# A change to a kernel

A Trainium2 kernel in raw Bass. Each change is traced through the code before it is run; then its result is given, and at the end why.

## The inputs

From the reference program:

~~~python
D_MODEL = 1024
BATCH = 1
SEQ = 256
DEPTH = 2
CTX_LEN = 256
GRID_W = 64
MLA_HEADS = 8
QK_NOPE_DIM = 64
QK_ROPE_DIM = 32
QK_HEAD_DIM = QK_NOPE_DIM + QK_ROPE_DIM
V_HEAD_DIM = 64
Q_LORA_RANK = 256
KV_LORA_RANK = 128
MLA_OUT = MLA_HEADS * V_HEAD_DIM
CONV_DIM = 512
CONV_K = 3
IN_SPLITS = [Q_LORA_RANK,
             Q_LORA_RANK + KV_LORA_RANK,
             Q_LORA_RANK + KV_LORA_RANK + QK_ROPE_DIM,
             Q_LORA_RANK + KV_LORA_RANK + QK_ROPE_DIM + CONV_DIM,
             Q_LORA_RANK + KV_LORA_RANK + QK_ROPE_DIM + 2 * CONV_DIM]
D_IN = Q_LORA_RANK + KV_LORA_RANK + QK_ROPE_DIM + 3 * CONV_DIM
KV_COL_START = Q_LORA_RANK
KV_COL_END = Q_LORA_RANK + KV_LORA_RANK + QK_ROPE_DIM
MIX_WIDTH = MLA_OUT + CONV_DIM
D_FF = 2816
N_MOD = 9
ROPE_BASE = 10000.0
EPS = 1e-6
Q_BLOCK = 128
ATTN_SCALE = 1.0 / math.sqrt(QK_HEAD_DIM)
DEPTH_2 = 1
D_MIX = D_MODEL
ML_HEADS = 4
ML_HEAD_DIM = 128
ML_WIDTH = ML_HEADS * ML_HEAD_DIM
HG_HEADS = 4
CONV_W = 3
def setup_inputs(seed=0):
    out = dict(first_inputs(seed))
    for name, value in second_inputs(seed + 1).items():
        if name != "x":
            out[name + "_2"] = value
    return out
def setup_inputs(seed=0):
    import zlib
    import numpy as np
    out = dict(_drawn_inputs(seed))
    spreads = {}
    factors = {'ctx': 3.245,
     'b_ada': 3.037,
     'q_norm_w': 8.0,
     'kv_norm_w': 8.0,
     'norm1_w_2': 2.976,
     'mlstm_norm_w_2': 14.704,
     'hgrn_lb_logits_2': 8.0,
     'hgrn_norm_w_2': 3.113,
     'norm2_w_2': 6.541}
    for name, (base, spread) in spreads.items():
        noise = np.random.default_rng([zlib.crc32(name.encode()), seed]).standard_normal(out[name].shape)
        drawn = base * np.exp(spread * noise) if base else spread * noise
        out[name] = __import__('jax').numpy.asarray(drawn.astype(out[name].dtype))
    for name, factor in factors.items():
        out[name] = (out[name] * factor).astype(out[name].dtype)
    return out
~~~

## The kernel

This version passes the check below. Parts that the changes do not touch are left out, as marked.

~~~python
from contextlib import ExitStack
import numpy as np
import concourse.bass as bass
from concourse import mybir
F32 = mybir.dt.float32
F32R = mybir.dt.float32r
U32 = mybir.dt.uint32
ACT = mybir.ActivationFunctionType
ALU = mybir.AluOpType
AX_X = mybir.AxisListType.X
P = 128
D = 1024
KC = D // P
CTX, LAT = 256, 256
T = CTX + LAT
FF = 2816
FC = FF // P
DEPTH = 2
N_MOD, N_MOD_2 = 9, 6
HEADS, NOPE, ROPE, VD = 8, 64, 32, 64
# ... lines 21 to 25 left out
EPS = 1e-6
SCALE = QK ** -0.5
UNIT = 2 * P
# ... lines 29 to 31 left out
N_SCALED = 3
MH = 4
MSCALE = P ** -0.5
# ... lines 35 to 49 left out
EARLY_CONSTS = 3 * P + 32 + 2 * LAT + 1
CONSTS, N_CONSTS = _columns(
# ... lines 52 to 54 left out
GROUPS = (KC, KC, FC - 2 * KC)
SIDES = {"ada0": N_MOD * D // UNIT, "ada1": N_MOD * D // UNIT, "mod": N_MOD_2 * D // UNIT}
# ... lines 57 to 60 left out
COLUMNS = [(name, j) for name, n in SIDES.items() for j in range(n * UNIT // P)
           if (name, j * P // UNIT) not in SIDE_UNITS]
# ... lines 63 to 68 left out
def sums_before(n):
    return sum(conditions(column) for column in COLUMNS[:n])
# ... lines 71 to 73 left out
    for name, first in (("10", 3), ("20", 2), ("11", 2)):
# ... lines 75 to 98 left out
AT = {unit: at for at, unit in enumerate(ORDER)}
# ... lines 100 to 120 left out
def build_program(nc, stream, sides_in, columns_in, cond_in, x_in, ctx2_in, params_in, consts_in, out, until=None):
    with ExitStack() as stack:
        def sb(name, shape):
            return stack.enter_context(nc.sbuf_tensor(name, shape, F32))
        raw = [sb(f"raw{s}", [P, KC, UNIT]) for s in range(RING)]
        x = sb("x", [P, KC, T])
        squares = sb("squares", [P, 4, T])
# ... lines 128 to 130 left out
        late = sb("late", [P, max(N_CONSTS - EARLY_CONSTS, 2 * D)])
        cond_rows = late[:, 0:2 * D].rearrange("p (c k) -> p c k", c=2)
        column_slots = sb("columns_raw", [P, COLUMN_RING, D])
        columns_raw = [column_slots[:, s, :] for s in range(COLUMN_RING)]
        cond = sb("cond", [P, KC, CENTRE + 32])
        mods = [sb(f"mod_{name}", [P, n * UNIT // P, 2]) for name, n in SIDES.items()]
# ... lines 137 to 143 stand in the diff
        shift_strip = sb("shift_strip", [P, KC, 34])
        w_hi = stack.enter_context(nc.sbuf_tensor("w_hi", [P, 2, KC, P], F32R))
        w_lo = stack.enter_context(nc.sbuf_tensor("w_lo", [P, 2, KC, P], F32R))
        with ExitStack() as shared:
            h_hi = shared.enter_context(nc.sbuf_tensor("h_hi", [P, KC, T], F32R))
            h_lo = shared.enter_context(nc.sbuf_tensor("h_lo", [P, KC, T], F32R))
# ... lines 150 to 153 left out
        bank = [stack.enter_context(nc.psum_tensor(f"bank{b}", [P, 512], F32)) for b in range(8)]
        sems = {}
        def sem(name):
            if name not in sems:
                sems[name] = stack.enter_context(nc.semaphore(name))
            return sems[name]
        def param(name, a=0, n=None):
            first, width = PARAMS[name]
            return params[:, first + a:first + a + (width - a if n is None else n)]
        def const(name, a=0, n=None, rows=P):
            first, width = CONSTS[name]
            held, first = (consts, first) if first < EARLY_CONSTS else (late, first - EARLY_CONSTS)
            return held[0:rows, first + a:first + a + (width - a if n is None else n)]
        ident, ones = const("ident"), const("ones")
# ... lines 168 to 173 left out
        column_done = sem("column_done")
# ... lines 175 to 179 left out
        x_updated = sem("x_updated")
        UPDATES = [f"{s}{i}" for i in range(DEPTH) for s in ("ffn1", "mix", "ffn2")]
        BANKED = UPDATES + ["mix_b", "ffn_b"]
        NORMS = [(f"norm{n + 1}{i}", 3 * i + n, CTX if i == DEPTH - 1 and n == 2 else 0)
# ... lines 184 to 186 left out
        NORM_AT = {name: n for n, (name, _, _) in enumerate(NORMS)}
        UPDATED = {name: updates for name, updates, _ in NORMS}
        START = {name: t0 for name, _, t0 in NORMS}
# ... lines 190 to 192 left out
        TURNED_BANK = (6, 7, 0, 1)
        SUM_BANK, SPREAD_BANK = 4, 5
        norm_rms, norm_rinv = small[:, 64:68], small[:, 68:72]
        ADDED = KC - 2
        square_sum = rinv
        norm_diag = rms
        def earlier(name, counts):
            return sum(1 for n, (other, _, t0) in enumerate(NORMS) if n < NORM_AT[name] and counts(other, t0))
        def modulated(name, t0):
            return not name.startswith("final")
# ... lines 203 to 209 stand in the diff
            return bank[6 if name == "norm10" else SUM_BANK]
        def raw_parts(name, kc=KC):
            return (1 if START[name] else 2) * kc + sum((1 if START[other] else 2) * KC for other in DELAYED[:DELAYED.index(name)])
# ... lines 213 to 216 left out
        areas = [((lambda kc: h_hi[:, kc, :]), (lambda kc: h_lo[:, kc, :])),
                 ((lambda kc: hidden_hi[:, TAIL + kc, :]), (lambda kc: hidden_lo[:, TAIL + kc, :]))]
        OPERAND_AREA = {"norm10": 1, "norm20": 0, "norm30": 0, "norm11": 1, "norm21": 0, "norm31": 0, "norm_a": 0}
        RAW_AREA = {"norm10": 0, "norm20": 1, "norm30": 1, "norm11": 0, "norm21": 1, "norm31": 1}
# ... lines 221 to 226 left out
        unit_bias = small[:, 76:84].rearrange("p (s c) -> p s c", s=2)
        delayed_bias = [[[unit_bias[:, sub, 2 * u + which:2 * u + which + 1] for which in range(2)] for sub in range(2)]
# ... lines 229 to 238 stand in the diff
            return KC * (UPDATES.index(update) if update in UPDATES else 3 * DEPTH + 1 + BANKED.index(update) - 3 * DEPTH)
        IN_BANK = (0, 1, 2, 3) + (6, 7, 2, 3) * 3
# ... lines 241 to 244 left out
        class Chain:
            def __init__(self, engine, name):
                self.engine, self.sem, self.n = engine, sem(name), 0
            def mark(self, instruction):
                self.n += 1
                instruction.then_inc(self.sem, 1)
                return self.n
            def wait(self, n):
                self.engine.wait_ge(self.sem, n)
            def link(self, instruction):
                self.wait(self.mark(instruction))
# ... lines 256 to 314 left out
        gate_h = column_slots.rearrange("p s (k t) -> p (s k) t", t=LAT)
# ... lines 316 to 323 left out
        border_squares = [arena[:, kc, 0:CTX] for kc in range(KC)]
        ctx_h = [arena[:, KC + kc, 0:CTX] for kc in range(KC)]
        ctx_rms, ctx_rinv, rms_row = arena[:, 2 * KC, 0:CTX], arena[:, 2 * KC + 1, 0:CTX], arena[0:1, 2 * KC + 2, 0:CTX]
# ... lines 327 to 343 left out
        def modulation(name, kc, which):
            if name in ("norm_a", "norm_b"):
                mod, j = mods[2], ("norm_a", "norm_b").index(name)
            else:
                mod, j = mods[int(name[5])], int(name[4]) - 1
            shift = KC * 3 * j + kc
            return scales[:, kc, which:which + 1], mod[:, shift, which:which + 1]
# ... lines 351 to 391 left out
        def _(pe):
# ... lines 393 to 399 left out
                    pe.wait_ge(sem("rms_ready"), At.norms)
# ... lines 401 to 467 left out
                pe.wait_ge(sem("square_added"), adds_before(name) + adds(name))
# ... lines 469 to 471 left out
                last.then_inc(sem("norm_summed"), 1)
                At.norms = n + 1
            def spread_scale(name):
                pe.wait_ge(sem("rinv_ready"), DELAYED.index(name) + 1)
                for tc in range((T - START[name]) // P):
                    last = nc.tensor.matmul(sum_bank(name)[:, tc * P:(tc + 1) * P], norm_rinv[:, tc:tc + 1].broadcast_to([P, P]),
                                            ident, start=True, stop=True, skip_group_check=True)
                last.then_inc(sem("rinv_spread"), 1)
                At.delayed = DELAYED.index(name) + 1
            def raw_unit(name, unit, accs, start, marks, at):
                n, t0, k = NORM_AT[name], START[name], DELAYED.index(name)
                hi, lo = normed(start, RAW_AREA[name])
# ... lines 484 to 521 left out
            def bias_sums(k, at):
# ... lines 523 to 525 left out
                for u in range(RAW_UNITS):
                    full_wait(pe, at + u)
                    for kc in range(KC):
                        g = 32 * (kc % 4)
                        last = nc.tensor.matmul(bank[BIAS_BANK][g:g + 32, 0:UNIT], shift_strip[:, kc, 2 - 2 * u:34 - 2 * u],
                                                raw[(at + u) % RING][:, kc, :],
                                                start=u == 0 and kc < 4, stop=u == 1 and kc >= 4, skip_group_check=True)
# ... lines 533 to 555 stand in the diff
                n, t0 = NORM_AT[name], START[name]
                pe.wait_ge(sem("side_done"), At.turned)
                for k, part in enumerate((square_sum, squares[:, 2, :], squares[:, 3, :])):
                    if k == 0:
                        pe.wait_ge(sem("square_added"), adds_before(name) + adds(name))
                    else:
                        pe.wait_ge(sem("square_ready"), KC * n + ADDED + k)
# ... lines 563 to 567 left out
                last.then_inc(sem("norm_summed"), 1)
                At.norms = n + 1
                pe.wait_ge(sem("diag_ready"), diags_before(name) + (T - t0) // P)
                nc.tensor.matmul(bank[SPREAD_BANK][:, 0:T - t0], ones, norm_diag[:, 0:T - t0], start=True, stop=True)\
                    .then_inc(sem("rinv_spread"), 1)
            def swiglu(name, norm, norm_after):
                f, t0 = FFNS.index(name), START[norm]
                operand = normed(t0, OPERAND_AREA[norm])
                def pair(p):
# ... lines 577 to 585 left out
                    if p == 0:
                        _, last = joint_product(accs, [operand] * 2, await_chunk)
# ... lines 588 to 597 left out
            def down(name, update, hidden_before, t0, norm_after):
                before = KC * BANKED.index(update)
                operand = (lambda kc: hidden_parts(name, kc)[0][:, t0:]), (lambda kc: hidden_parts(name, kc)[1][:, t0:])
                for j in range(4 * len(GROUPS)):
                    at = AT[f"down{name}", j]
                    g, pair_of_chunks = j % len(GROUPS), j // len(GROUPS)
                    full_wait(pe, at)
                    if name == "21" and j == CTX_SUM:
                        pe.wait_ge(sem("ctx_added"), KC - 1)
                        nc.tensor.matmul(bank[SUM_BANK][:, 0:CTX], ones, border_squares[0], start=True, stop=True)\
                            .then_inc(sem("ctx_summed"), 1)
# ... lines 609 to 621 stand in the diff
                    full_wait(pe, AT[name, j])
                    if j == 0 and await_chunk:
# ... lines 624 to 626 left out
                    if j == 3:
                        pe.wait_ge(x_updated, before_updates(update) + 2)
# ... lines 629 to 746 left out
            def projections():
                def await_chunk(part, kc):
                    pe.wait_ge(sem(part), h_before("norm_a") + kc + 1)
                full_wait(pe, AT["gate", 0])
                full_wait(pe, AT["in", 0])
                pe.wait_ge(sem("ctx_ready"), KC)
# ... lines 753 to 758 stand in the diff
                    if m >= 1:
                        pe.wait_ge(sem("value_moved"), m)
                    for c in range(4):
                        last = nc.tensor.transpose(bank[4][:, c * P:(c + 1) * P], squares[:, m % 2, c * P:(c + 1) * P], ident)
# ... lines 763 to 775 left out
            def hgrn():
# ... lines 777 to 809 left out
                def ctx_product(hd):
                    for d in range(2):
                        for c in range(2):
                            last = nc.tensor.matmul(bank[hd][:, c * LAT:(c + 1) * LAT], hg_ctx_keys[d][:, hd, c * P:(c + 1) * P],
                                                    hg_queries[d][:, hd, :], start=d == 0 and c == 0, stop=d == 1,
                                                    skip_group_check=True)
# ... lines 816 to 838 left out
            def mlstm():
                pe.wait_ge(sem("late_consts"), 16)
# ... lines 841 to 845 left out
                        last = nc.tensor.matmul(bank[2][:, at:at + MH], u_rows[d][:, c * P:(c + 1) * P], const("ident", 0, MH, rows=MH),
                                                start=True, stop=True)
                    for b in range(2):
                        at = 2 * 4 * MH + MH * (2 * d + b)
                        last = nc.tensor.matmul(bank[2][:, at:at + MH], floor_rows[d][:, b * P:(b + 1) * P], const("ident", 0, MH, rows=MH),
                                                start=True, stop=True)
# ... lines 852 to 876 left out
                for n in range(2 * MH):
# ... lines 878 to 885 left out
                    for b in range(2):
                        chunks = [c for c in range(4) if c < 2 or lat_valid(d, c - 2)[0] <= b * P < lat_valid(d, c - 2)[1]]
# ... lines 888 to 897 left out
            def conv_ffn():
# ... lines 899 to 905 left out
                                pe.wait_ge(sem("h_ready"), h_before("norm_b") + kc + 1)
# ... lines 907 to 911 left out
                pe.sem_inc(sem("up_moved"), 3)
# ... lines 913 to 916 left out
            pe.sem_inc(sem("pair_moved"), 3)
# ... lines 918 to 922 left out
            for i in range(DEPTH):
                swiglu(f"1{i}", f"norm1{i}", f"norm2{i}")
# ... lines 925 to 931 stand in the diff
                out_product("out", "mix_b", CTX, "norm_b",
                            lambda part, kc: pe.wait_ge(sem("mixed_b" if part == "h_ready" else "out_high"), kc + 1))
                conv_ffn()
        @block.scalar
        def _(act):
# ... lines 937 to 939 left out
            def convert(at, sub, chunks=KC):
                buffer = At.half % 2
                full_wait(act, at)
                if At.half:
                    act.wait_ge(half_begun, At.half)
                nc.scalar.activation(w_hi[:, buffer, 0:chunks, :], raw[at % RING][:, 0:chunks, sub * P:(sub + 1) * P], ACT.Copy)\
                    .then_inc(half_high, 1)
                At.half += 1
            def side(b):
# ... lines 949 to 951 left out
                nc.scalar.activation(side_row[:, :], bank[ROW_BANK][:, 0:UNIT], ACT.Copy).then_inc(sem("side_row"), 1)
            def cond_silu(b):
                act.wait_ge(loaded, 32 + 16 * (b + 1))
                nc.scalar.activation(late[:, 0:2 * D], late[:, 0:2 * D], ACT.Silu).then_inc(sem("cond_rows"), 1)
            def square(name, kc):
# ... lines 957 to 967 stand in the diff
                    act.wait_ge(sem("ctx2_loaded"), 16)
                for kc in range(2 * (n - CTX_SQUARES), 2 * (n - CTX_SQUARES) + 2):
                    if 0 <= kc < KC:
                        nc.scalar.activation(border_squares[kc], x[:, kc, 0:CTX], ACT.Square).then_inc(sem("ctx_squared"), 1)
# ... lines 972 to 976 left out
                if 0 <= kc < KC:
# ... lines 978 to 980 left out
                    nc.scalar.activation(h_hi[:, kc, 0:CTX], ctx_h[kc], ACT.Copy).then_inc(sem("ctx_high"), 1)
# ... lines 982 to 989 left out
            def delayed_norm(name, first, second, third):
# ... lines 991 to 1003 left out
                act.wait_ge(sem("norm_summed"), n + 1)
                nc.scalar.activation(norm_rms[:, 0:(T - t0) // P], sum_bank(name)[:, 0:(T - t0) // P], ACT.Sqrt, bias=const("eps"),
                                     scale=1.0 / D).then_inc(sem("rms_ready"), 1)
                if k:
                    convert(second, 0)
                act.wait_ge(sem("rinv_spread"), n + 1)
# ... lines 1010 to 1013 left out
                for kc in range(KC + 1):
# ... lines 1015 to 1017 left out
                    if kc == 5:
                        act.wait_ge(sem("bias_sum"), k + 1)
                        nc.scalar.activation(side_row[:, :], bank[BIAS_BANK][:, 0:UNIT], ACT.Copy).then_inc(sem("bias_row"), 1)
                convert(third, 0)
            def modulate(name, kc):
                hi = areas[OPERAND_AREA[name]][0]
                t0 = START[name]
                if t0 == 0 and kc < KC:
                    act.wait_ge(sem("h_scaled"), h_before(name) + kc + 1)
                    s, b = modulation(name, kc, 1)
                    own.mark(nc.scalar.activation(scaled[:, kc % N_SCALED, 0:CTX], scaled[:, kc % N_SCALED, 0:CTX], ACT.Identity, bias=b, scale=s))
                if kc > 0:
                    act.wait_ge(sem("h_lat_ready"), h_before(name) + kc)
                    own.wait(own.n - (1 if kc < KC and t0 == 0 else 0))
                    nc.scalar.activation(hi(kc - 1)[:, t0:], scaled[:, (kc - 1) % N_SCALED, t0:], ACT.Copy).then_inc(sem("h_high"), 1)
            def norm(name, squared=0, then=None):
                n, t0 = NORM_AT[name], START[name]
# ... lines 1035 to 1045 stand in the diff
                    return
                for kc in range(KC + 1):
                    if t0 == 0 and kc < KC:
                        act.wait_ge(sem("h_scaled"), h_before(name) + kc + 1)
                        s, b = modulation(name, kc, 1)
                        own.mark(nc.scalar.activation(squares[:, kc % 4, 0:CTX], squares[:, kc % 4, 0:CTX], ACT.Identity, bias=b, scale=s))
                    if kc > 0:
                        act.wait_ge(sem("h_lat_ready"), h_before(name) + kc)
# ... lines 1054 to 1059 stand in the diff
                    act.wait_ge(sem("pair_ready"), p + (UP * f + 1))
                    nc.scalar.activation(squares[:, j, t0:], bank[PAIR_BANKS[j][0]][:, 0:T - t0], ACT.Silu).then_inc(sem("silu_ready"), 1)
                def delayed_silu(p=0):
# ... lines 1063 to 1068 left out
                def high(p, j):
                    act.wait_ge(sem("pair_moved"), p + (UP * f + 4))
                    nc.scalar.activation(hidden_parts(name, p)[0][:, t0:], squares[:, j, t0:], ACT.Copy).then_inc(sem("hidden_high"), 1)
# ... lines 1072 to 1161 left out
                    act.wait_ge(sem("h_ready"), h_before(f"norm2{i}") + KC)
# ... lines 1163 to 1189 left out
                nc.scalar.activation(gate_tmp[0], gate_tmp[0], ACT.Ln, bias=const("ones", 0, 1)).then_inc(sem("gate_log"), 1)
# ... lines 1191 to 1280 left out
                nc.scalar.activation(hg_sums, hg_sums, ACT.Sqrt, bias=const("eps"), scale=1.0 / P).then_inc(sem("hg_rms"), 1)
# ... lines 1282 to 1310 left out
                nc.scalar.activation(ml_sums, ml_sums, ACT.Sqrt, bias=const("eps"), scale=1.0 / P).then_inc(sem("ml_rms"), 1)
# ... lines 1312 to 1337 left out
            def conv_ffn():
# ... lines 1339 to 1348 left out
                def gate(p, j):
# ... lines 1350 to 1375 left out
            nc.scalar.activation(small[:, 72:73], const("eps"), ACT.Sqrt)
            side(0)
            for i in range(DEPTH):
# ... lines 1379 to 1390 stand in the diff
                norm("norm_b", ADDED)
                conv_ffn()
                norm("final2", ADDED)
        @block.vector
        def _(dve):
# ... lines 1396 to 1398 left out
            def convert(at, sub, chunks=KC):
                buffer = At.half % 2
                dve.wait_ge(half_high, At.half + 1)
                nc.vector.tensor_tensor(w_lo[:, buffer, 0:chunks, :], raw[at % RING][:, 0:chunks, sub * P:(sub + 1) * P],
                                        w_hi[:, buffer, 0:chunks, :].bitcast(F32), ALU.subtract).then_inc(half_ready, 1)
                At.half += 1
            def side(b):
# ... lines 1406 to 1409 left out
                bias = param("b_ada0", 2 * j, 2 * n).rearrange("p (n q) -> p n q", q=2).unsqueeze(3).broadcast_to([P, n, 2, 2])
# ... lines 1411 to 1418 left out
            def column(n):
# ... lines 1420 to 1422 left out
                bias = param("b_mod" if name == "mod" else f"b_{name}", j, 1)
# ... lines 1424 to 1452 left out
            def raw_low(name, kc):
                for k, (which, a, b) in enumerate(halves(name)):
                    hi, lo = (part(kc)[:, a:b] for part in areas[RAW_AREA[name]])
# ... lines 1456 to 1460 left out
                dve.wait_ge(sem("square_ready"), KC * n + kc + 1)
                dve.wait_ge(sem("square_added"), adds_before(name) + kc - 1)
                nc.vector.tensor_tensor(square_sum[:, t0:], square_sum[:, t0:], squares[:, kc % 4, t0:], ALU.add).then_inc(sem("square_added"), 1)
            def delayed_norm(name, first, second, third):
# ... lines 1465 to 1473 left out
                dve.wait_ge(sem("rms_ready"), n + 1)
# ... lines 1475 to 1480 left out
                hi, lo = areas[OPERAND_AREA[name]]
                before = h_before(name)
                for kc in range(KC + 2):
                    if kc < KC:
                        if kc >= N_SCALED:
                            dve.wait_ge(sem("h_ready"), before + kc - N_SCALED + 1)
                        nc.vector.tensor_tensor(scaled[:, kc % N_SCALED, t0:], x[:, kc, t0:], norm_scale[:, t0:], ALU.mult)\
                            .then_inc(sem("h_scaled"), 1)
                    if 1 <= kc <= KC:
                        dve.wait_ge(sem("h_scaled"), before + kc)
                        s, b = modulation(name, kc - 1, 0)
                        target = scaled[:, (kc - 1) % N_SCALED, CTX:]
                        nc.vector.tensor_scalar(target, target, s, b, ALU.mult, ALU.add).then_inc(sem("h_lat_ready"), 1)
                    if kc >= 2:
                        c = kc - 2
                        dve.wait_ge(sem("h_high"), before + c + 1)
                        nc.vector.tensor_tensor(lo(c)[:, t0:], scaled[:, c % N_SCALED, t0:], hi(c)[:, t0:].bitcast(F32), ALU.subtract)\
                            .then_inc(sem("h_ready"), 1)
# ... lines 1499 to 1502 left out
                nc.vector.tensor_copy(small[:, 76:84], bank[BIAS_BANK][:, UNIT:UNIT + 8]).then_inc(sem("bias_moved"), 1)
            def gate_factors(which, j, factor):
                first = KC * (3 * j + 2)
                modulated_by(which, first, KC)
                own.link(nc.vector.tensor_scalar(gates[:, :, :], mods[which][:, first:first + KC, :], factor, None, ALU.mult))
# ... lines 1508 to 1520 stand in the diff
                    convert(*then)
                dve.wait_ge(sem("rinv_spread"), n + 1)
                factor = bank[SPREAD_BANK][:, 0:T - t0]
                if name.startswith("final"):
                    for kc in range(KC):
                        nc.vector.scalar_tensor_tensor(x[:, kc, t0:], x[:, kc, t0:], param(name, kc, 1), factor,
                                                       ALU.mult, ALU.mult).then_inc(x_updated, 1)
                    return
                split = name != "norm_b"
                before = h_before(name)
                marks = []
                for kc in range(KC + 2):
                    if kc < KC:
                        target = gate_h[:, kc, :] if split else h[:, kc, t0:]
                        nc.vector.tensor_tensor(target, x[:, kc, t0:], factor, ALU.mult).then_inc(sem("h_scaled"), 1)
                    if 1 <= kc <= KC:
                        dve.wait_ge(sem("h_scaled"), before + kc)
                        s, b = modulation(name, kc - 1, 0)
                        target = gate_h[:, kc - 1, :] if split else h[:, kc - 1, CTX:]
                        nc.vector.tensor_scalar(target, target, s, b, ALU.mult, ALU.add)\
                            .then_inc(sem("h_lat_ready" if split else "h_ready"), 1)
                    if split and kc >= 2:
                        c = kc - 2
                        dve.wait_ge(sem("h_high"), before + c + 1)
                        dve.wait_ge(sem("h_lat_ready"), before + c + 1)
# ... lines 1546 to 1551 stand in the diff
                    dve.wait_ge(sem("silu_ready"), p + (UP * f + 1))
                    nc.vector.tensor_tensor(squares[:, j, t0:], squares[:, j, t0:], bank[PAIR_BANKS[j][1]][:, 0:T - t0], ALU.mult)\
# ... lines 1554 to 1559 left out
                def delayed_product(p=0):
                    dve.wait_ge(sem("bias_moved"), DELAYED.index(norm_name) + 1)
# ... lines 1562 to 1568 left out
                def rest(p, j):
                    dve.wait_ge(sem("hidden_high"), p + (UP * f + 1))
                    hi, lo = hidden_parts(name, p)
# ... lines 1572 to 1599 left out
            def update_chunk(name, kc, t0):
                dve.wait_ge(sem("acc_ready"), KC * BANKED.index(name) + kc + 1)
                acc = bank[OUT_BANK[kc]]
                for start, which in ((0, 1), (CTX, 0)):
                    if start >= t0:
                        last = nc.vector.scalar_tensor_tensor(x[:, kc, start:start + CTX], acc[:, start - t0:start - t0 + CTX],
                                                              gates[:, kc, which:which + 1], x[:, kc, start:start + CTX],
                                                              ALU.mult, ALU.add)
                last.then_inc(x_updated, 1)
# ... lines 1609 to 1614 stand in the diff
                    kc = n - CTX_SCALED
                    nc.vector.tensor_tensor(ctx_h[kc], x[:, kc, 0:CTX], ctx_rinv, ALU.mult).then_inc(sem("ctx_scaled"), 1)
                if 0 <= n - CTX_LOW < KC:
# ... lines 1618 to 1621 left out
            def down(name, update, t0, which, j_gate, factor, norm_after, ahead=()):
                delayed = norm_after in DELAYED
                for n in range(2 * 4 * len(GROUPS)):
# ... lines 1625 to 1628 left out
                    if n < len(ahead):
                        ahead[n]()
                    if name == "21":
# ... lines 1632 to 1637 stand in the diff
                    if done >= 0 and done // 2 % len(GROUPS) == len(GROUPS) - 1:
                        update_chunk(update, 2 * (done // 2 // len(GROUPS)) + done % 2, t0)
# ... lines 1640 to 1666 left out
            def mla_and_conv(i):
                tag, t0 = f"mix{i}", CTX if i == DEPTH - 1 else 0
                def delayed_latents(u=0):
                    dve.wait_ge(sem("latent_sum"), 4 * i + 2 * u + 2)
                    for sub in range(2):
                        c, first = 2 * u + sub, t0 if u == 0 else 0
                        target = latent[:, c, :] if c < 3 else q_heads[:, HEADS, :]
# ... lines 1674 to 1808 left out
            def qk_conv(group, c):
# ... lines 1810 to 1812 left out
                for source, target, rows, cols in windows:
                    source, target = (a.rearrange("p (r c) -> p r c", c=cols) for a in (source, target))
                    own.link(nc.vector.tensor_scalar(target, source, param("qk_conv", KC * 4 + 4 * group + c, 1), None, ALU.mult))
                    for tap, (ro, co), (ri, ci) in taps(rows, cols):
                        to = target[:, ro, co]
# ... lines 1818 to 1835 left out
            def diagonal_keys(c):
                nc.vector.tensor_tensor(hg_diagonal[:, c, :], hg_keys[0][:, c, :], hg_keys[1][:, c, :], ALU.add).then_inc(sem("hg_diagonal"), 1)
# ... lines 1838 to 1845 left out
            def projections():
                own.link(nc.vector.memset(v_ml[:, :, :, P:V1], 1.0))
                dve.wait_ge(sem("gate_sum"), 1)
# ... lines 1849 to 1854 stand in the diff
                        gate_rows(0)
                    if 18 <= n < 26:
# ... lines 1857 to 1867 left out
                dve.sem_inc(sem("hg_query_updated"), 1)
                dve.sem_inc(sem("hg_key_updated"), 1)
            def hgrn():
                dve.wait_ge(sem("late_consts"), 16)
# ... lines 1872 to 1878 left out
                def update(what, level):
# ... lines 1880 to 1883 left out
                    for d in range(2):
                        target, half = (hg_queries[d], 1 - d) if what == "query" else (hg_keys[d], d)
                        part = blocks(target, size)[:, :, :, half, :]
                        other = totals(size)[d][:, :, :, 1 - half].unsqueeze(3).broadcast_to(shape)
# ... lines 1888 to 2060 left out
            dve.sem_inc(sem("scales_ready"), 1)
            for i in range(DEPTH):
                t0 = CTX if i == DEPTH - 1 else 0
                down(f"1{i}", f"ffn1{i}", 0, i, 0, 0.5, f"norm2{i}", swiglu(f"1{i}", f"norm1{i}"))
                mla_and_conv(i)
# ... lines 2066 to 2075 stand in the diff
                mlstm()
                gate_factors(2, 0, 1.0)
# ... lines 2078 to 2081 left out
                norm("final2")
        @block.gpsimd
        def _(pool):
# ... lines 2085 to 2091 stand in the diff
                        pool.wait_ge(sem("square_added"), adds_before(name) + kc - 1)
                    first = squares[:, 0, t0:] if kc == 1 else square_sum[:, t0:]
                    nc.gpsimd.tensor_tensor(square_sum[:, t0:], first, squares[:, kc % 4, t0:], ALU.add).then_inc(sem("square_added"), 1)
            add_squares("norm10")
            for i in range(DEPTH):
# ... lines 2097 to 2118 left out
                if i == DEPTH - 1 and until is None:
                    for kc in range(1, KC):
                        pool.wait_ge(sem("ctx_squared"), kc + 1)
# ... lines 2122 to 2128 stand in the diff
def columns(v):
    v = np.asarray(v)
    return v.reshape(-1, P).T
def lay_params(a):
    out = np.zeros((P, N_PARAMS), np.float32)
    def put(name, value, rows=P):
        first, width = PARAMS[name]
# ... lines 2136 to 2158 left out
def lay_consts():
    out = np.zeros((P, N_CONSTS), np.float32)
    def put(name, value, first_row=0):
        first, _ = CONSTS[name]
# ... lines 2163 to 2263 left out
~~~

## The check

Each version is built for the chip and then run in the instruction-level simulator with its race detector on. The run must end, and the outputs must be finite and agree with the reference within bounds. A version can fail by a data race, a semaphore race, a deadlock, NaN or inf, wrong values, a read of memory that it has not written, or a refusal by the build. The simulator fills memory that was never written with NaN and refuses most reads of bytes that still belong to an earlier tile. The race detector takes semaphore waits and drains, with what follows from them, as order. Queue order serves between TensorE's matmuls and transposes, except in the row-tile case below; on another engine it does not order a compute instruction's write after an earlier compute instruction's read, whatever the distance. It also counts as data races, when nothing orders them, two engines on one PSUM bank and 32-partition quadrant, reads included; two matmuls from different row tiles of one tiling mode into one bank and quadrant; and two Pool instructions in which different Q7 cores both read or both write the same 16 partitions, the cores being counted from each operand's start partition. A wait on an engine's compute instruction covers its earlier compute instructions. Most reads of SBUF or PSUM bytes last written under another tensor's name are refused, padding included.

## Change 1, to the kernel above

~~~diff
--- before.py
+++ after.py
@@ -137,7 +137,7 @@
         scales = sb("scales", [P, KC, 2])
         gates = sb("gates", [P, KC, 2])
         side_row = sb("side_row", [P, UNIT])
-        small = sb("small", [P, 84])
+        small = sb("small", [P, 116])
         scratch = sb("scratch", [P, N_SCALED + 1, T])
         scaled, rms = scratch[:, 0:N_SCALED, :], scratch[:, N_SCALED, :]
         column_products = [scratch[:, 2 * c:2 * c + 2, :].rearrange("p a t -> p (a t)") for c in range(2)]
@@ -203,7 +203,7 @@
         DELAYED = ["norm10", "norm20", "norm30", "norm11", "norm21", "norm31"]
         DELAYED_FFN = [name for name in DELAYED if name[4] != "2"]
         def adds(name):
-            return KC - 1 if name in DELAYED else 0 if name == "norm_a" else ADDED - 1
+            return KC - 1 if name in DELAYED else {"final1": KC, "norm_a": 0}.get(name, ADDED - 1)
         def adds_before(name):
             return sum(adds(other) for other, _, _ in NORMS[:NORM_AT[name]])
         def sum_bank(name):
@@ -229,10 +229,15 @@
                         for u in range(RAW_UNITS)]
         BIAS_BANK = 5
         norm_scale = rms
+        sum_weights = small[:, 96:112].rearrange("p (k w) -> p k w", w=2)
+        eps_squared = small[:, 112:113]
+        JOINED_BANK, FACTOR_BANK, FINAL_BANK = 5, 4, 7
         def h_before(name):
             return KC * earlier(name, modulated)
         def joint(name):
             return name[:5] in ("norm1", "norm2", "norm3") or name == "norm_a"
+        def sums_done(name):
+            return sum(1 for other, _, _ in NORMS[:NORM_AT[name]] if other not in ("final1", "norm_a"))
         def diags_before(name):
             return sum((T - t0) // P for other, _, t0 in NORMS[:NORM_AT[name]] if other not in DELAYED)
         def before_updates(update):
@@ -533,23 +538,23 @@
                         if k == u == 0 and kc == KC - 1:
                             last.then_inc(unit_begun, 1)
                 last.then_inc(sem("bias_sum"), 1)
-            def border_norm_sum(name):
-                n, t0 = NORM_AT[name], START[name]
-                for kc in range(KC):
-                    pe.wait_ge(sem("square_ready"), KC * n + kc + 1)
-                    last = nc.tensor.matmul(bank[SUM_BANK][:, 0:LAT], ones, border_squares[kc], start=kc == 0, stop=kc == KC - 1)
-                    if kc == 0:
+            def joined_sums(kc):
+                first = START["final1"]
+                pe.wait_ge(sem("square_ready"), KC * NORM_AT["final1"] + kc + 1)
+                if kc == 0:
+                    pe.wait_ge(sem("sum_weights"), 1)
+                for tc in range((T - first) // P):
+                    last = nc.tensor.matmul(bank[JOINED_BANK][:, 2 * tc:2 * tc + 2], squares[:, kc % 4, first + tc * P:first + (tc + 1) * P],
+                                            sum_weights[:, kc, :], start=kc == tc == 0, stop=kc == KC - 1, skip_group_check=True)
+                    if kc == KC - 1 and tc == 0:
                         last.then_inc(half_begun, 1)
-                last.then_inc(sem("norm_summed"), 1)
-                At.norms = n + 1
-                pe.wait_ge(sem("rms_ready"), n + 1)
-                for tc in range((T - t0) // P):
-                    last = nc.tensor.matmul(bank[SUM_BANK][:, CTX + tc:CTX + tc + 1], rms_row[:, tc * P:(tc + 1) * P], ones[0:1, 0:1],
-                                            start=True, stop=True, skip_group_check=True)
-                last.then_inc(sem("rms_turned"), 1)
-                pe.wait_ge(sem("diag_ready"), diags_before(name) + (T - t0) // P)
-                for tc in range((T - t0) // P):
-                    last = nc.tensor.matmul(bank[SPREAD_BANK][:, tc * P:(tc + 1) * P], norm_rinv[:, tc:tc + 1].broadcast_to([P, P]), ident,
+                last.then_inc(sem("square_added"), 1)
+            def joined_spread(name, to):
+                chunks = (T - START[name]) // P
+                first = chunks if name == "final1" else 0
+                pe.wait_ge(sem("diag_ready"), diags_before("final1") + chunks * (2 if name == "final1" else 1))
+                for tc in range(chunks):
+                    last = nc.tensor.matmul(bank[to][:, tc * P:(tc + 1) * P], norm_rinv[:, first + tc:first + tc + 1].broadcast_to([P, P]), ident,
                                             start=True, stop=True, skip_group_check=True)
                 last.then_inc(sem("rinv_spread"), 1)
             def norm_sum(name):
@@ -609,13 +614,21 @@
                     pe.wait_ge(sem("hidden_ready"), hidden_before + min(KC * (g + 1), FC) if j < len(GROUPS) else hidden_before + FC)
                     if j == 3 * len(GROUPS):
                         pe.wait_ge(x_updated, before_updates(update) + 2)
+                    if norm_after == "final1" and g == 2 and j > len(GROUPS):
+                        for kc in (2 * pair_of_chunks - 2, 2 * pair_of_chunks - 1):
+                            joined_sums(kc)
                     for sub in range(2):
                         c = 2 * pair_of_chunks + sub
                         last = split_product(bank[OUT_BANK[c]][:, 0:T - t0], At.half, operand, GROUPS[g], KC * g, sub == 0,
                                              g == 0, g == len(GROUPS) - 1)
                         if g == len(GROUPS) - 1:
                             last.then_inc(sem("acc_ready"), 1)
-                if norm_after not in DELAYED:
+                if norm_after == "final1":
+                    joined_sums(KC - 2)
+                    joined_sums(KC - 1)
+                    At.norms = NORM_AT["norm_a"] + 1
+                    joined_spread("norm_a", FACTOR_BANK)
+                elif norm_after not in DELAYED:
                     norm_sum(norm_after)
             def out_product(name, update, t0, norm_after, await_chunk=None):
                 for j in range(4):
@@ -753,6 +766,7 @@
                 gate, first = joint_product([bank[6][:, :], bank[0][:, 0:LAT]], [normed(0), normed(CTX)], await_chunk, 2)
                 gate.then_inc(sem("gate_sum"), 1)
                 first.then_inc(sem("projection_sum"), 1)
+                joined_spread("final1", FINAL_BANK)
                 def turn(n):
                     m = V_HALVES.index(n)
                     pe.wait_ge(sem("projected"), n + 1)
@@ -925,7 +939,6 @@
                 mla_and_conv(i)
                 swiglu(f"2{i}", f"norm3{i}", f"norm1{i + 1}" if i + 1 < DEPTH else "final1")
             if until is None:
-                border_norm_sum("norm_a")
                 projections()
                 hgrn()
                 mlstm()
@@ -957,11 +970,8 @@
                 n, t0, u = NORM_AT[name], START[name], UPDATED[name]
                 if u > 0:
                     act.wait_ge(x_updated, KC * (u - 1) + kc + 1)
-                if name == "norm_a":
-                    nc.scalar.activation(border_squares[kc], x[:, kc, t0:], ACT.Square).then_inc(sem("square_ready"), 1)
-                    return
                 if kc >= 4:
-                    act.wait_ge(sem("square_added"), adds_before(name) + max(1, kc - 4))
+                    act.wait_ge(sem("square_added"), adds_before(name) + (kc - 3 if name == "final1" else max(1, kc - 4)))
                 nc.scalar.activation(squares[:, kc % 4, t0:], x[:, kc, t0:], ACT.Square).then_inc(sem("square_ready"), 1)
             def context_norm(n):
                 if n == CTX_SQUARES:
@@ -1035,11 +1045,9 @@
                 nc.scalar.activation(small[:, 72:73], const("eps"), ACT.Sqrt)
                 for kc in range(squared, KC):
                     square(name, kc)
-                act.wait_ge(sem("norm_summed"), n + 1)
-                target, sums = (rms_row, bank[SUM_BANK][0:1, 0:LAT]) if name == "norm_a" else \
-                    (norm_rms[:, 0:(T - t0) // P], bank[SUM_BANK][:, 0:(T - t0) // P])
-                nc.scalar.activation(target, sums, ACT.Sqrt, bias=const("eps", rows=1 if name == "norm_a" else P), scale=1.0 / D)\
-                    .then_inc(sem("rms_ready"), 1)
+                act.wait_ge(sem("norm_summed"), sums_done(name) + 1)
+                nc.scalar.activation(norm_rms[:, 0:(T - t0) // P], bank[SUM_BANK][:, 0:(T - t0) // P], ACT.Sqrt, bias=const("eps"),
+                                     scale=1.0 / D).then_inc(sem("rms_ready"), 1)
                 if then is not None:
                     convert(*then)
                 if not modulated(name, t0) or name == "norm_b":
@@ -1054,6 +1062,24 @@
                         own.wait(own.n - (1 if kc < KC and t0 == 0 else 0))
                         nc.scalar.activation(areas[OPERAND_AREA[name]][0](kc - 1)[:, t0:], gate_h[:, kc - 1, :], ACT.Copy)\
                             .then_inc(sem("h_high"), 1)
+            def joined_norm():
+                chunks = (T - START["final1"]) // P
+                sums = bank[JOINED_BANK][:, 0:2 * chunks].rearrange("p (c w) -> p w c", w=2)
+                for kc in range(ADDED, KC):
+                    square("final1", kc)
+                nc.scalar.activation(small[:, 72:73], const("eps"), ACT.Sqrt)
+                act.wait_ge(sem("square_added"), adds_before("final1") + KC)
+                nc.scalar.activation(norm_rms[:, 0:chunks], sums[:, 1, :], ACT.Sqrt, bias=eps_squared, scale=1.0 / D).then_inc(sem("rms_ready"), 1)
+                act.sem_inc(sem("square_ready"), KC)
+                nc.scalar.activation(norm_rms[:, chunks:2 * chunks], sums[:, 0, :], ACT.Sqrt, bias=const("eps"), scale=1.0 / D)\
+                    .then_inc(sem("rms_ready"), 1)
+                convert(AT["gate", 0], 0)
+                act.wait_ge(column_done, sums_before(len(COLUMNS)))
+                act.dma_start(late[:, 0:N_CONSTS - EARLY_CONSTS], consts_in[:, EARLY_CONSTS:]).then_inc(sem("late_consts"), 16)
+                convert(AT["in", 0], 0)
+                for kc in range(KC):
+                    act.wait_ge(sem("h_lat_ready"), h_before("norm_a") + kc + 1)
+                    nc.scalar.activation(h_hi[:, kc, CTX:], gate_h[:, kc, :], ACT.Copy).then_inc(sem("h_high"), 1)
             def swiglu(name, norm_name, norm_after):
                 f, t0 = FFNS.index(name), START[norm_name]
                 def silu(p, j):
@@ -1379,12 +1405,8 @@
                 swiglu(f"1{i}", f"norm1{i}", f"norm2{i}")
                 mla_and_conv(i)
                 swiglu(f"2{i}", f"norm3{i}", f"norm1{i + 1}" if i + 1 < DEPTH else "final1")
-            norm("final1", ADDED)
             if until is None:
-                convert(AT["gate", 0], 0)
-                act.wait_ge(column_done, sums_before(len(COLUMNS)))
-                act.dma_start(late[:, 0:N_CONSTS - EARLY_CONSTS], consts_in[:, EARLY_CONSTS:]).then_inc(sem("late_consts"), 16)
-                norm("norm_a", 0, (AT["in", 0], 0))
+                joined_norm()
                 projections()
                 hgrn()
                 mlstm()
@@ -1508,13 +1530,9 @@
             def norm(name, then=None):
                 n, t0 = NORM_AT[name], START[name]
                 chunks = (T - t0) // P
-                if name == "norm_a":
-                    dve.wait_ge(sem("rms_turned"), 1)
-                    nc.vector.reciprocal(norm_rinv[:, 0:chunks], bank[SUM_BANK][:, CTX:CTX + chunks]).then_inc(sem("diag_ready"), chunks)
-                else:
-                    dve.wait_ge(sem("rms_ready"), n + 1)
-                    own.link(nc.vector.reciprocal(norm_rinv[:, 0:chunks], norm_rms[:, 0:chunks]))
-                for tc in range(chunks) if name != "norm_a" else ():
+                dve.wait_ge(sem("rms_ready"), n + 1)
+                own.link(nc.vector.reciprocal(norm_rinv[:, 0:chunks], norm_rms[:, 0:chunks]))
+                for tc in range(chunks):
                     nc.vector.tensor_scalar(norm_diag[:, tc * P:(tc + 1) * P], ident, norm_rinv[:, tc:tc + 1], None, ALU.mult)\
                         .then_inc(sem("diag_ready"), 1)
                 if then is not None:
@@ -1546,6 +1564,31 @@
                         hi, lo = areas[OPERAND_AREA[name]]
                         nc.vector.tensor_tensor(lo(c)[:, t0:], gate_h[:, c, :], hi(c)[:, t0:].bitcast(F32), ALU.subtract)\
                             .then_inc(sem("h_ready"), 1)
+            def joined_norm():
+                n, chunks = NORM_AT["final1"], (T - START["final1"]) // P
+                for part in range(2):
+                    some = slice(part * chunks, (part + 1) * chunks)
+                    dve.wait_ge(sem("rms_ready"), n + part + 1)
+                    nc.vector.reciprocal(norm_rinv[:, some], norm_rms[:, some]).then_inc(sem("diag_ready"), chunks)
+                convert(AT["gate", 0], 0)
+                convert(AT["in", 0], 0)
+                dve.wait_ge(sem("rinv_spread"), n + 1)
+                before, hi, lo = h_before("norm_a"), *areas[OPERAND_AREA["norm_a"]]
+                for kc in range(KC + 2):
+                    if kc < KC:
+                        nc.vector.tensor_tensor(gate_h[:, kc, :], x[:, kc, CTX:], bank[FACTOR_BANK][:, 0:LAT], ALU.mult).then_inc(sem("h_scaled"), 1)
+                    if 1 <= kc <= KC:
+                        dve.wait_ge(sem("h_scaled"), before + kc)
+                        s, b = modulation("norm_a", kc - 1, 0)
+                        nc.vector.tensor_scalar(gate_h[:, kc - 1, :], gate_h[:, kc - 1, :], s, b, ALU.mult, ALU.add).then_inc(sem("h_lat_ready"), 1)
+                    if kc >= 2:
+                        c = kc - 2
+                        dve.wait_ge(sem("h_high"), before + c + 1)
+                        nc.vector.tensor_tensor(lo(c)[:, CTX:], gate_h[:, c, :], hi(c)[:, CTX:].bitcast(F32), ALU.subtract).then_inc(sem("h_ready"), 1)
+            def final_update(kc):
+                dve.wait_ge(sem("rinv_spread"), NORM_AT["norm_a"] + 1)
+                nc.vector.scalar_tensor_tensor(x[:, kc, CTX:], x[:, kc, CTX:], param("final1", kc, 1), bank[FINAL_BANK][:, 0:LAT],
+                                               ALU.mult, ALU.mult).then_inc(x_updated, 1)
             def swiglu(name, norm_name):
                 f, t0 = FFNS.index(name), START[norm_name]
                 def product(p, j):
@@ -1609,6 +1652,7 @@
             def context_norm(n):
                 if n == CTX_RINV:
                     factors(2, 0, ("norm_a",))
+                    own.link(nc.vector.tensor_tensor(scales[:, :, 0], scales[:, :, 0], param("final1"), ALU.mult))
                     dve.wait_ge(sem("ctx_rms"), 1)
                     own.link(nc.vector.reciprocal(ctx_rinv, ctx_rms))
                 if 0 <= n - CTX_SCALED < KC:
@@ -1632,6 +1676,12 @@
                         context_norm(n)
                     if n == 3:
                         gate_factors(which, j_gate, factor)
+                        if norm_after == "final1":
+                            own.mark(nc.vector.memset(sum_weights[:, :, 0], 1.0))
+                            own.mark(nc.vector.memset(eps_squared, EPS * EPS))
+                            own.link(nc.vector.tensor_tensor(sum_weights[:, :, 1], param("final1"), param("final1"), ALU.mult))
+                            own.link(nc.vector.tensor_scalar(sum_weights[:, :, 1], sum_weights[:, :, 1], EPS, None, ALU.add))
+                            dve.sem_inc(sem("sum_weights"), 1)
                         if delayed:
                             delayed_factors(norm_after)
                     done = n - 1
@@ -1849,6 +1899,8 @@
                 own.link(nc.vector.tensor_scalar(squares[:, 3, :], bank[6][:, :], param("gate_b"), None, ALU.add))
                 for n in range(len(HALVES_B) - 1):
                     convert(AT["in", (n + 1) // 2], (n + 1) % 2)
+                    if n < KC:
+                        final_update(n)
                     if 8 <= n < 16:
                         qk_conv((n - 8) // 4, n % 4)
                     if n == 18:
@@ -2066,10 +2118,8 @@
                 gate_factors(i, 1, 1.0)
                 out_product(f"out{i}", f"mix{i}", t0, f"norm3{i}")
                 down(f"2{i}", f"ffn2{i}", t0, i, 2, 0.5, f"norm1{i + 1}" if i + 1 < DEPTH else "final1", swiglu(f"2{i}", f"norm3{i}"))
-            norm("final1")
             if until is None:
-                convert(AT["gate", 0], 0)
-                norm("norm_a", (AT["in", 0], 0))
+                joined_norm()
                 bounds_of_decay()
                 projections()
                 hgrn()
@@ -2085,7 +2135,7 @@
             own = Chain(pool, "gpsimd_own")
             def add_squares(name):
                 n, t0 = NORM_AT[name], START[name]
-                pool.wait_ge(sem("norm_summed"), n) if n else None
+                pool.wait_ge(sem("norm_summed"), sums_done(name)) if n else None
                 for kc in range(1, ADDED):
                     pool.wait_ge(sem("square_ready"), KC * n + kc + 1)
                     if kc > 1:
@@ -2122,7 +2172,8 @@
                         if kc > 1:
                             pool.wait_ge(sem("ctx_added"), kc - 1)
                         nc.gpsimd.tensor_tensor(border_squares[0], border_squares[0], border_squares[kc], ALU.add).then_inc(sem("ctx_added"), 1)
-                add_squares(f"norm1{i + 1}" if i + 1 < DEPTH else "final1")
+                if i + 1 < DEPTH:
+                    add_squares(f"norm1{i + 1}")
             if until is None:
                 add_squares("norm_b")
                 add_squares("final2")
~~~

### Trace

1. Hunks in order.
- `small` grows from 84 to 116 columns.
- `adds("final1")` becomes 8.
- New names: `sum_weights` (96:112), `eps_squared` (112), banks 5, 4 and 7, and `sums_done`.
- PE: `border_norm_sum` goes; `joined_sums` (bank 5) and `joined_spread` (banks 4, 7) arrive. They are called in `down`, at its end, and in `projections`.
- ACT: `square` loses its norm_a branch, `norm` waits on `sums_done`, and `joined_norm` is new.
- DVE: `norm` is simplified. `joined_norm` and `final_update` are new, `scales[:, :, 0]` is multiplied by final1, and the weights are built at n == 3.
- Pool: it waits on `sums_done` and drops the final1 adds.

2. Algebra. Let S0 = sum x², S1 = sum w²x², r² = S0/D + eps. Applying norm_a to x·w/r gives x·w/sqrt(S1/D + eps·r²) = x·w/sqrt((S1 + eps·S0)/D + eps²). The second weight is w·w + EPS and the bias is `EPS * EPS`, so they match. The factor w enters through `scales[:, :, 0]`, and the latents use `modulation("norm_a", kc - 1, 0)`. The shift is untouched, and so is column 1, used for the context. The values agree.

3. Sum layout. For tc = 0, 1 the output is `[128, 2]` at columns 0:2 and 2:4. Only kc = tc = 0 has start, which clears the bits of bank 5. The tc = 1 matmul then finds clear bits and overwrites; later kc add. That is the first idiom in the Trainium skill's PSUM page. The view `"p (c w) -> p w c"` takes columns 1, 3 for norm_a and 0, 2 for final1. ACT writes norm_a to `norm_rms[:, 0:2]` and final1 to 2:4. `joined_spread` reads from 0 for norm_a and from 2 for final1. Correct.

4. Are the weights written before use? The memsets are marked. The product is linked, which waits on an own count covering the memsets; the in-place add follows and is linked. Then `sem_inc(sem("sum_weights"), 1)` runs, and PE waits for 1 at kc = 0. ACT's read of `eps_squared` follows `square_added`, hence PE, hence that wait. Both interleaved columns are written under the name `small`. Closed.

5. Slot reuse in `squares`. Before final1's 0..7, `adds_before` is 6·7 = 42. kc = 4 waits for 43 (joined_sums(0)), kc = 5 for 44, kc = 7 for 46. Each is the reader of the same slot.

6. Can PE and ACT wait on each other? PE calls sums (0, 1) at j = 5, (2, 3) at j = 8, (4, 5) at j = 11, and (6, 7) after the loop. Chunks 0, 1 finish at j = 2 (halves 4, 5), and DVE updates them at n = 5, 6. At j = 5 halves 10, 11 are next. ACT's convert of half 10 passes; half 11 needs half 10 begun. A cycle would need ACT to place square(1) behind convert 11, five halves after the chunk finished. ACT's loop is left out; the printed DVE lag is one half. Square(4) needs only the j = 5 sums, while its own chunk comes at j = 8. No cycle appears in the printed lines.

7. Is bank 5 free during down? The OUT_BANK table is left out. The wait `before_updates(update) + 2` at j = 9 fits six distinct banks with chunks 6, 7 reusing those of 0, 1. The context sum uses bank 4 during this same down, so bank 4 is not one of them, while BIAS and SPREAD own bank 5. The DVE bias read of bank 5 precedes the hidden products, which PE waits for through `hidden_ready`. Sides use an unprinted ROW_BANK; nothing printed places one in bank 5 after j = 5.

8. Counts.
- `norm_summed`: norm_b has `sums_done` = 6, so ACT waits 7 and PE makes the seventh. final2 waits 8.
- `rms_ready`: two more, 7 and 8; DVE waits 7 then 8.
- `diag_ready`: 2 then 4. PE waits 2 and 4, and `diags_before("norm_b")` = 4.
- `rinv_spread`: 7 (norm_a, DVE n + 1 = 7), then 8 (`final_update`), and norm_b gets 9.
- `square_added`: 42 + 8 = 50 before norm_b, whose Pool add makes 51.
- `square_ready`: 56, plus `sem_inc` 8 = 64; norm_b counts from there.

Could that `sem_inc` satisfy a PE wait early? ACT first waits for all eight sums, and every such PE wait is ahead of those. It cannot.

9. Half buffers. The removed block incremented `half_begun` once, at kc == 0. The new one does so once, at kc = 7, tc = 0, while `square_added` goes on tc = 1. With L the next half, gate needs L and `in` needs L + 1; the increment comes after every down product. Whether `norm_sum` also incremented it for final1 is in left-out lines. One advance is what lets two halves be converted before a joint product, and the printed block supplied that one. The counts remain consistent.

10. `gate_h` overlays the column slots. Formerly norm_a's `rms_ready` came after ACT's `column_done` wait; now it comes before. Does DVE overwrite column data too early? DVE first runs `convert(AT["in", 0], 0)`, which waits on `half_high` from ACT's convert, issued after `act.wait_ge(column_done, ...)`. That wait covers the columns and closes the suspicion.

11. The DVE loop. Scaling is followed by a wait on `h_scaled`. The tensor_scalar is followed by ACT's `h_lat_ready` wait and DVE's `h_high` wait, which orders the subtraction behind both. At kc = 8, `before + 8` covers all reads of x, so `final_update` may write x. ACT's squares read x before `rms_ready`. PE wrote bank 4 before `rinv_spread` 7. The transposes into bank 4 come after the joint product's `h_ready` waits, which cover DVE's reads.

12. Bank 7. PE writes it after the joint product; earlier DVE accumulator reads precede the final squares. DVE reads it for n = 0..7. The bank list for the projection halves is left out; the printed part shows 6, 0 and 4 only, with no write to 7 in that window. `x_updated` still gains eight before mix_b's KC·7 base. Later update chunks follow through DVE work that PE waited for.

13. `scales`: `factors` is called, then a tensor_tensor reads what it wrote. The Trainium skill's VectorE page warns that a DVE read after a write needs a wait. The body of `factors` is left out. `gate_factors` ends in `own.link`, and the start-up code raises `scales_ready` by a separate `sem_inc`, which suits a linked helper. Context reads take the column 1 bytes, which the new write skips.

14. Pool's norm_b wait weakens from 8 to 6, but `square_ready` 66 follows all of the above. The `norm_rinv` rewrite in norm_b follows PE's reads through `rinv_spread` 8. `small` grows by 128 bytes per partition, which is small.

15. No fault is established. The riskiest new access is DVE's `gate_h` write over the column slots, closed by the `half_high` wait of `convert(AT["in", 0], 0)`. What remains open is bank 7 in the unprinted projection loop and the end of `factors`. The forecast is a pass.

Verdict before the run: it passes the check (chance of passing: 80 in 100).

### Result

The version passed the check. It also gave the right result on a Trainium2 chip.

## Why change 1 passed

A near version failed with a semaphore race:

~~~text
SemaphoreRace: Activation (I-15193) increments semaphore 168:square_ready from 56 to 64 and is not ordered after PE (I-10308)'s wait for it >= 55, which can be met by Activation (I-15189) (incremented it to 55) and also by this update: on hardware the wait may pass after either.
~~~

From that version to this one:

~~~diff
--- before.py
+++ after.py
@@ -1068,8 +1068,8 @@
                 for kc in range(ADDED, KC):
                     square("final1", kc)
-                act.sem_inc(sem("square_ready"), KC)
                 nc.scalar.activation(small[:, 72:73], const("eps"), ACT.Sqrt)
                 act.wait_ge(sem("square_added"), adds_before("final1") + KC)
                 nc.scalar.activation(norm_rms[:, 0:chunks], sums[:, 1, :], ACT.Sqrt, bias=eps_squared, scale=1.0 / D).then_inc(sem("rms_ready"), 1)
+                act.sem_inc(sem("square_ready"), KC)
                 nc.scalar.activation(norm_rms[:, chunks:2 * chunks], sums[:, 0, :], ACT.Sqrt, bias=const("eps"), scale=1.0 / D)\
                     .then_inc(sem("rms_ready"), 1)
~~~

The semaphore at stake is `square_ready`. The `square_ready` increments for `final1` are 8, from 48 to 56. `norm_a` no longer squares, so ACT adds the missing 8 in one step with `act.sem_inc(sem("square_ready"), KC)`. PE's `joined_sums(6)` waits for 8·6 + 7 = 55, and `joined_sums(7)` for 56.

In the passing version the jump stands behind `act.wait_ge(sem("square_added"), adds_before("final1") + KC)`, that is 42 + 8 = 50. PE raises `square_added` to 50 only on the last matmul of `joined_sums(7)`, after all eight of its `square_ready` waits. So no PE wait for 49 to 56 can be met by the jump.

The near version had the jump directly after the squares, with no wait on PE between. Its message names exactly this pair: ACT's increment from 56 to 64 and PE's wait for >= 55, which ACT's I-15189 should meet. The rule, from the message, is that a wait must not be open to an increment that is ordered neither after it nor after the increments that it counted.

The Trainium skill's PSUM page adds that a sequencer-only increment can fire while earlier engine work is still in flight. On a chip the early jump could therefore likely let PE read a square not yet written (not run).

The trace in hindsight. The forecast was right. Step 8 decided it: it asked whether the `sem_inc` could satisfy a PE wait early, and closed that with ACT's wait for all eight sums, the very order the near version lacked. Recounted, its values hold: 50, 56 to 64, `rms_ready` 7 and 8, `rinv_spread` 7, 8 and 9. Step 15 ranked the `gate_h` write as riskiest; the near run shows that the place of the `square_ready` jump was a real risk too. Steps 6, 7, 9, 12 and 13 rested partly on left-out lines: ACT's down loop, the bank tables, `norm_sum` and the body of `factors`. The result settles those doubts for this version in the simulator, and the chip run gave the right result.

To carry over. When a change replaces removed per-chunk increments with one bulk `sem_inc` to keep later counts aligned, check that the engine raising it first waits on something the consumer signals after its last lower-valued wait on that semaphore, or for the increments that those waits count (an explicit drain serves too where these are the engine's own).
